# A change to a kernel

A Trainium2 kernel in Tile for eight cores. Each change is traced through the code before it is run; then its result is given, and at the end why.

## The inputs

From the reference program:

~~~python
D_MODEL = 1024
BATCH = 1
SEQ = 512
DEPTH = 1
GRID_W = 64
CTX_LEN = 256
RET_W = D_MODEL // 2
RET_HEADS = 4
RET_HEAD_DIM = RET_W // RET_HEADS
RET_CHUNK = 128
ROPE_BASE = 10000.0
ROPE_FREQS = RET_HEAD_DIM // 4
FNET_W = D_MODEL // 4
FNET_GROUPS = 4
FNET_GROUP_DIM = FNET_W // FNET_GROUPS
GMLP_W = D_MODEL // 4
GMLP_GROUPS = 4
GMLP_GROUP_DIM = GMLP_W // GMLP_GROUPS
GMLP_CHUNK = 128
N_BRANCH = 3
D_FF = 4 * D_MODEL
EPS = 1e-6
IN_W = 4 * RET_W + FNET_W + 2 * GMLP_W + N_BRANCH * D_MODEL
IN_SPLITS = (RET_W, 2 * RET_W, 3 * RET_W, 4 * RET_W, 4 * RET_W + FNET_W,
             4 * RET_W + FNET_W + GMLP_W, 4 * RET_W + FNET_W + 2 * GMLP_W)
kernel_name = "hybrid_retention_fourier_sgu_prefix_dit"
_first_inputs = setup_float32
_narrow_inputs = setup_float32
~~~

## The kernel

This version passes the check below. Parts that the changes do not touch are left out, as marked.

~~~python
import numpy as np
import ml_dtypes
from concourse import mybir
import concourse.bass as bass
from concourse.masks import make_identity
from concourse.libnrt import PhysicalAddress, get_dma_mask_from_physical, logical_to_physical_core_id
from concourse.kernels.custom_comms.operand import DstId, remote_transfer
BF = mybir.dt.bfloat16
F32 = mybir.dt.float32
ACT = mybir.ActivationFunctionType
ALU = mybir.AluOpType
AX = mybir.AxisListType
C8 = ("core_a", "core_b", "hbm")
GROUPS = [list(range(8))]
EPS = 1e-6
def input_shard_spec():
    ab = ("core_b", "hbm")
    return {
        "x": (None, "core_a", None),
        "ctx": (None, "core_a", None),
        "c": (None, C8),
        "c_ctx": (C8,),
# ... lines 23 to 34 left out
def _tables():
# ... lines 36 to 66 left out
    for pp in range(2):
# ... lines 68 to 73 left out
    rope = rope.astype(ml_dtypes.bfloat16)
    return rope, shared[:, 144:400].astype(ml_dtypes.bfloat16), per.astype(ml_dtypes.bfloat16), sel.astype(ml_dtypes.bfloat16)
def kernel(tc, ins, outs):
    nc = tc.nc
    V, S, P, T, Y = nc.vector, nc.scalar, nc.gpsimd, nc.tensor, nc.sync
# ... lines 79 to 84 left out
    with ExitStack() as es:
# ... lines 86 to 88 left out
        def sb(shape, dt, name, tag=None):
            return pool.tile(shape, dt, name=name, tag=tag or name)
        cnt = [0]
        def bank(shape=(128, 512), dt=F32):
            cnt[0] += 1
            return psp.tile(list(shape), dt, name=f"bk{cnt[0]}", tag="bk")
        def after(later, earlier, reason="pace"):
            tc.add_manual_dep(later.ins, earlier.ins.name,
                              mybir.DependencyInfo(mybir.DependencyClass.Sync, mybir.DependencyReason.DATA), reason=reason)
        R1 = sb([128, 8, 32], F32, "R1")
        R2 = sb([128, 8, 32], F32, "R2")
        G = sb([128, 4, 512], BF, "G")
        RX = sb([128, 2, 512], BF, "RX")
        RC = sb([128, 2, 384], BF, "RC")
        RY = [[sb([128, 4, 128], BF, f"RY{a}{i}") for i in range(2)] for a in range(2)]
        H = [[sb([128, 8, 128], BF, f"H{a}{i}") for i in range(2)] for a in range(2)]
        RV = [[sb([128, 8, 128], BF, f"RV{a}{i}") for i in range(2 - a)] for a in range(2)]
        RVh = [sb([128, 8, 64], BF, f"RVh{i}") for i in range(2)]
        OG = [sb([128, 8, 256], BF, f"OG{i}") for i in range(2)]
        cc = es.enter_context(tc.collective(
            replica_groups=GROUPS, sems=20,
            shared_outs=[R1[:], R2[:], G[:], RX[:], RC[:]] + [t[:] for z in (RY, H, RV) for w in z for t in w] + [o[:] for o in OG + RVh]))
        sems = list(cc.sems)
        def gather(dst, src):
            s = sems.pop(0)
            inc = cc.remote_dma_broadcast_einops(dst, src, remote_sem=s, repeat="R p f -> S p R f")
            cc.wait_inc(s, inc, acquire=[dst])
        def p2p(groups, arrived=None):
            used = [None if callable(g) else sems.pop(0) for g in groups]
            for arm in tc.SwitchCoreId([mybir.EngineType.Pool], n=256):
                me = arm.logical % 8
                here = int(arm) % 128
                for g, sem in zip(groups, used):
                    writes, engines = g[:2]
                    todo = []
                    for to, src, dst in writes(me):
                        there = logical_to_physical_core_id(arm.logical - me + to, arm.node_id_4, trn_type="TRN2")
                        todo.append((get_dma_mask_from_physical(here, there), there, src, dst))
                    todo.sort(key=lambda w: w[0].bit_count())
                    taken, out = 0, []
                    for mask, there, src, dst in todo:
                        free = mask & ~taken
                        mine = sum(1 << e for e in [e for e in range(16) if free >> e & 1][:engines])
                        assert mine.bit_count() == engines
                        taken |= mine
                        pa = PhysicalAddress.from_phys(there)
                        out.append(remote_transfer(dst_ids=[DstId(rid=pa.rid, pnc=pa.pnc)], dma_engine_mask=mine,
                                                   remote_sem=sem.sem, src=src, dst=dst))
                    cc.remote_dma_fused(out)
                    if arrived is not None:
                        arrived(sem, me)
            if arrived is None:
                for g, sem in zip(groups, used):
                    cc.wait_inc(sem, g[2], acquire=[g[3]])
        def pair(dst, src):
            return lambda me: [(to, src, dst[:, me // 4]) for to in (me % 4, me % 4 + 4)], 8, 16, dst[:]
        def quad(dst, src):
            return lambda me: [(me - me % 4 + to, src(to), dst[:, me % 4]) for to in range(4)], 4, 16, dst[:]
        def a2a(dst, src):
            s = sems.pop(0)
            inc = cc.remote_dma_broadcast_einops(dst, src, remote_sem=s, rearrange="R p S f -> S p R f")
            cc.wait_inc(s, inc, acquire=[dst])
        cT = sb([128, 2], BF, "cT")
        xs = sb([128, 2, 1024], BF, "xs")
        cs = sb([128, 1, 1024], BF, "cs")
# ... lines 154 to 173 left out
        S.dma_start(out=wm[:, 0:1024], in_=ins["w_mod"][0, :, 0:1024])
        Y.dma_start(out=cT[:, 1:2], in_=ins["c_ctx"][:].rearrange("(p o) -> p o", o=1))
        S.dma_start(out=wm[:, 1024:2048], in_=ins["w_mod"][0, :, 1024:2048])
# ... lines 177 to 183 left out
        q_ = []
        def load(out, in_, dep=None, big=True):
            d = Y.dma_start(out=out, in_=in_)
            if dep is not None:
                after(d, dep)
            elif big and len(q_) >= 2:
                after(d, q_[-2])
            if big:
                q_.append(d)
            return d
        base_b = sb([128, 1], BF, "base_b")
        Y.dma_start(out=base_b[:], in_=per_d[bass.ds(half_, 1), :, 776:777].rearrange("o p f -> p (o f)"))
        ident = sb([128, 128], BF, "ident")
        make_identity(nc, ident[:])
        vrow1 = sb([24, 128], BF, "vrow1")
        vrow2 = sb([56, 128], BF, "vrow2")
        bm = ins["b_mod"][0].rearrange("(j p) -> j p", p=128)
        P.dma_start(out=vrow1[0:16, :], in_=bm[0:16, :])
        P.dma_start(out=vrow1[16:24, :], in_=ins["g_pre_mix"][0].rearrange("(j p) -> j p", p=128))
        lgt = sb([128, 2], BF, "lgt")
        ws = sb([128, 128], BF, "ws")
# ... lines 205 to 207 left out
        def loads(first):
            load(wk[:], win[:, :, bass.ds(hh * 128 + 512, 128)], dep=first)
            load(wv[:], win[:, :, bass.ds(hh * 128 + 1024, 128)])
            load(rope[:], rope_d[bass.ds(half_, 1)].rearrange("o p f -> p (o f)"), big=False)
            load(sh[:], shared_d[:], big=False)
            load(wq[:], win[:, :, bass.ds(hh * 128, 128)])
            load(wfuv[:, :, 0, :], win[:, :, bass.ds(hh * 64 + 2048, 64)], big=False)
            load(wfuv[:, :, 1, :], win[:, :, bass.ds(hh * 64 + 2304, 64)])
            load(wfuv[:, :, 2, :], win[:, :, bass.ds(hh * 64 + 2560, 64)], big=False)
            load(wg[:], win[:, :, bass.ds(hh * 128 + 1536, 128)])
            load(wgt[0][:], win[:, :, bass.ds(hh * 256 + 2816, 256)])
            load(ws[:], ins["sgu_w_s"][0, 0], big=False)
            load(gnr[:], ins["sgu_norm"][:].broadcast_to([128, 64]), big=False)
            load(bsc[:], ins["sgu_b_s"][0, 0].rearrange("(p o) -> p o", o=1), big=False)
# ... lines 222 to 234 left out
        def loads3(first):
            load(wm[:, 4096:6144], ins["w_mod"][0, :, 4096:6144], dep=first)
            load(wo[:], ins["w_out"][0].rearrange("(k p) n -> p k n", p=128))
            load(wup[:, 0:4], wupv[:, 0:4])
        P.dma_start(out=lgt[:], in_=ins["ret_decay_logit"][0].rearrange("a b -> b a").broadcast_to([128, 2]))
        iot = sb([128, 640], F32, "iot", "iot_a")
        P.iota(iot[:], pattern=[[1, 640]], base=-384, channel_multiplier=-1, allow_small_or_imprecise_dtypes=True)
        wu = sb([128, 512], BF, "wu")
        V.memset(wu[:], 0.0)
        epst = sb([128, 1], F32, "epst")
        V.memset(epst[:], EPS)
        one_d = sb([128, 128], BF, "one_d")
        V.memset(one_d[:], 1.0 / 1024.0)
# ... lines 248 to 250 left out
        V.memset(ones[:], 1.0)
        def rsq(out, in_, bias=None):
            if bias is None:
                S.activation(out=out, in_=in_, func=ACT.Ln)
            else:
                S.activation(out=out, in_=in_, func=ACT.Ln, bias=bias)
            S.activation(out=out, in_=out, func=ACT.Exp, scale=-0.5)
        WB = [bank()]
        def warm(n, w=512):
            for _ in range(n):
                T.matmul(WB[0][:, 0:w], lhsT=wu[:, 0:128], rhs=wu[:, 0:w], start=True, stop=True)
        ce = sb([128, 2], F32, "ce")
        cb = sb([128, 2], BF, "cb")
        s1 = sb([128, 32], F32, "s1")
        sA = sb([128, 6], F32, "sA")
        sB = sb([128, 6], F32, "sB")
        rr = sb([128, 6], F32, "rr")
        junk = sb([128, 512], BF, "junk")
        junk2 = sb([128, 512], BF, "junk2")
        def src(t):
            return xs[:, t, :] if t < 2 else cs[:, 0, :]
        def squares(t):
            S.activation(out=junk[:], in_=src(t)[:, 0:512], func=ACT.Square, scale=1.0 / 32.0, accum_out=sA[:, t:t + 1])
            V.scalar_tensor_tensor(out=junk2[:], in0=src(t)[:, 512:1024], scalar=1.0 / 1024.0, in1=src(t)[:, 512:1024],
                                   op0=ALU.mult, op1=ALU.mult, accum_out=sB[:, t:t + 1])
        def rnorm(t):
            c = slice(t, t + 1)
            V.scalar_tensor_tensor(out=sA[:, c], in0=sA[:, c], scalar=EPS, in1=sB[:, c], op0=ALU.add, op1=ALU.add)
            S.activation(out=rr[:, c], in_=sA[:, c], func=ACT.Ln)
            S.activation(out=rr[:, c], in_=rr[:, c], func=ACT.Exp, scale=-0.5)
        dgr = sb([128, 128], BF, "dgr")
        def scale_t(t, a, eng=1):
            d = src(t)[:, a * 512:a * 512 + 512]
            if eng:
                return V.tensor_scalar(out=d, in0=d, scalar1=rr[:, t:t + 1], scalar2=None, op0=ALU.mult)
            return S.activation(out=d, in_=d, func=ACT.Copy, scale=rr[:, t:t + 1])
        def trans(t):
            for k in range(8):
                T.transpose(xb[k // 3][:, k % 3, t * 128:t * 128 + 128], src(t)[:, k * 128:k * 128 + 128], ident[:])
        def stat(t0, t1):
            V.scalar_tensor_tensor(out=sA[:, t0:t1], in0=sA[:, t0:t1], scalar=EPS, in1=sB[:, t0:t1], op0=ALU.add, op1=ALU.add)
        lx = sb([128, 2], F32, "lx")
        la = sb([128, 2], F32, "la")
        lg = sb([128, 2], F32, "lg")
        basef = sb([128, 1], F32, "basef")
        warm(7)
        S.activation(out=ce[:], in_=cT[:], func=ACT.Exp, scale=-1.0)
        V.tensor_scalar(out=ce[:], in0=ce[:], scalar1=1.0, scalar2=None, op0=ALU.add)
        V.reciprocal(out=ce[:], in_=ce[:])
        V.tensor_tensor(out=cb[:], in0=cT[:], in1=ce[:], op=ALU.mult)
        pv = bank([128, 64])
        pm = pv[:, 0:32].rearrange("p (a b) -> p a b", b=2)
        for j in range(16):
            T.matmul(pm[:, j, :], lhsT=wm[:, j * 128:j * 128 + 128], rhs=cb[:], start=True, stop=True)
        loads(S.copy(out=s1[:], in_=pv[:, 0:32]))
        gather(R1[:], s1[:])
        P.tensor_copy(out=basef[:], in_=base_b[:])
        P.tensor_scalar(out=lg[:], in0=lgt[:], scalar1=0.0, scalar2=None, op0=ALU.min)
        P.tensor_scalar(out=lx[:], in0=lg[:], scalar1=2.0, scalar2=None, op0=ALU.mult)
        P.tensor_tensor(out=lx[:], in0=lx[:], in1=lgt[:], op=ALU.subtract)
        squares(0)
        squares(1)
        stat(0, 2)
        warm(4)
        T.matmul(pv[:, 32:56], lhsT=vrow1[:], rhs=ident[0:24, 0:24], start=True, stop=True)
        vT = sb([128, 80], F32, "vT")
        S.copy(out=vT[:, 0:24], in_=pv[:, 32:56])
        rsq(rr[:, 0:2], sA[:, 0:2])
        m1 = sb([128, 32], F32, "m1")
        m1v = m1[:].rearrange("p (a b) -> p a b", b=2)
        scale_t(1, 1, 0)
        S.activation(out=la[:], in_=lx[:], func=ACT.Exp)
        S.activation(out=la[:], in_=la[:], func=ACT.Ln, bias=1.0)
        squares(2)
        scale_t(0, 0)
        scale_t(0, 1)
        scale_t(1, 0)
        V.tensor_reduce(out=m1[:], in_=R1[:].rearrange("p r f -> p f r"), axis=AX.X, op=ALU.add)
        V.tensor_tensor(out=m1v, in0=m1v, in1=vT[:, 0:16].unsqueeze(2).broadcast_to([128, 16, 2]), op=ALU.add)
        V.scalar_tensor_tensor(out=m1v[:, 8:16, :], in0=m1v[:, 8:16, :], scalar=1.0,
                               in1=vT[:, 16:24].unsqueeze(2).broadcast_to([128, 8, 2]), op0=ALU.add, op1=ALU.mult)
        stat(2, 3)
        xb = [bank([128, 3, 256], BF), bank([128, 3, 256], BF), bank([128, 2, 256], BF)]
        warm(4)
        trans(0)
        trans(1)
        warm(3)
        rsq(rr[:, 2:3], sA[:, 2:3])
        hT = sb([128, 8, 256], BF, "hT")
        hcT = sb([128, 8, 128], BF, "hcT")
        nlg = sb([128, 1], F32, "nlg")
        bf_ = sb([128, 1], F32, "bf_")
        bb_ = sb([128, 1], F32, "bb_")
        c2 = sb([128, 1], F32, "c2")
        c3 = sb([128, 1], F32, "c3")
        P.tensor_tensor(out=lg[:], in0=lg[:], in1=la[:], op=ALU.subtract)
        P.tensor_scalar(out=nlg[:], in0=lg[:, 1:2], scalar1=-1.0, scalar2=None, op0=ALU.mult)
        P.tensor_scalar(out=bf_[:], in0=basef[:], scalar1=256.0, scalar2=lg[:, 0:1], op0=ALU.add, op1=ALU.mult)
        P.tensor_scalar(out=bb_[:], in0=basef[:], scalar1=-512.0, scalar2=nlg[:], op0=ALU.add, op1=ALU.mult)
        P.tensor_tensor(out=c2[:], in0=basef[:], in1=nlg[:], op=ALU.mult)
        P.tensor_scalar(out=c3[:], in0=basef[:], scalar1=lg[:, 0:1], scalar2=c2[:], op0=ALU.mult, op1=ALU.subtract)
        ms1 = sb([128, 640], F32, "ms1", "z0")
        P.tensor_scalar(out=ms1[:], in0=iot[:], scalar1=lg[:, 0:1], scalar2=c3[:], op0=ALU.mult, op1=ALU.add)
        ms2 = sb([128, 640], F32, "ms2", "z1")
        def modul(dst, srcp, k, b, eng):
            if eng:
                V.tensor_scalar(out=dst, in0=srcp, scalar1=m1v[:, 8 + k, b:b + 1], scalar2=m1v[:, k, b:b + 1], op0=ALU.mult, op1=ALU.add)
            else:
                S.activation(out=dst, in_=srcp, func=ACT.Identity, scale=m1v[:, 8 + k, b:b + 1], bias=m1v[:, k, b:b + 1])
        KC = (3, 0, 4, 5, 1, 6, 2, 7)
        def hmod(k):
            modul(hT[:, k, :], xb[k // 3][:, k % 3, :], k, 0, k >= 3)
        for k in KC[:5]:
            hmod(k)
        V.tensor_scalar(out=dgr[:], in0=ident[:], scalar1=rr[:, 2:3], scalar2=None, op0=ALU.mult)
        for k in KC[5:]:
            hmod(k)
        V.scalar_tensor_tensor(out=ms2[:], in0=iot[:], scalar=nlg[:], in1=ms1[:], op0=ALU.mult, op1=ALU.min)
        KT = bank([128, 256])
        VB = bank([128, 2, 128])
        for k in KC:
            T.matmul(KT[:], lhsT=wk[:, k, :], rhs=hT[:, k, :], start=(k == 3), stop=(k == 7))
        CK = (4, 0, 5, 1, 6, 2, 7, 3)
        cbk = [bank([128, 4, 128]) for _ in range(2)]
        for k in CK:
            T.matmul(cbk[k // 4][:, k % 4, :], lhsT=src(2)[:, k * 128:k * 128 + 128], rhs=dgr[:], start=True, stop=True)
        def vproj(t):
            for k in KC:
                T.matmul(VB[:, t, :], lhsT=hT[:, k, t * 128:t * 128 + 128], rhs=wv[:, k, :], start=(k == 3), stop=(k == 7))
        def hcmod(k):
            modul(hcT[:, k, :], cbk[k // 4][:, k % 4, :], k, 1, k >= 4)
        KX = sb([128, 512], BF, "KX")
        CX = sb([128, 384], BF, "CX")
        M = sb([128, 640], BF, "M")
        MC = sb([128, 384], BF, "MC")
        E1 = sb([128, 384], BF, "E1")
        E2 = sb([128, 384], BF, "E2")
        DK = 128.0 ** -0.5
# ... lines 389 to 391 left out
        ks = sb([128, 256], BF, "ks")
        S.activation(out=ks[:], in_=KT[:], func=ACT.Copy, scale=DK)
        kr = sb([128, 256], BF, "kr")
        kt = sb([128, 256], BF, "kt")
        RK = bank([128, 256])
        T.matmul(RK[:], lhsT=rot, rhs=ks[:], start=True, stop=True)
        vproj(0)
        vproj(1)
        for k in (0, 1, 2, 3):
            hcmod(k)
        V.tensor_tensor(out=kr[:], in0=ks[:], in1=cosf, op=ALU.mult)
        hcmod(4)
        V.tensor_tensor(out=kt[:], in0=RK[:], in1=sinf, op=ALU.mult)
        V.tensor_tensor(out=KX[:, 0:256], in0=kr[:], in1=kt[:], op=ALU.add)
        for k in (5, 6, 7):
            hcmod(k)
        kxw = S.copy(out=KX[:, 256:512], in_=VB[:].rearrange("p t n -> p (t n)"))
        p2p([pair(RX, KX[:])])
        QB = bank([128, 256])
        for k in range(8):
            T.matmul(QB[:], lhsT=wq[:, k, :], rhs=hT[:, k, :], start=(k == 0), stop=(k == 7))
        qs = sb([128, 256], BF, "qs")
        S.copy(out=qs[:], in_=QB[:])
        CB = bank([128, 2, 128])
        for k in CK:
            T.matmul(CB[:, 0, :], lhsT=wk[:, k, :], rhs=hcT[:, k, :], start=(k == 4), stop=(k == 3))
        for k in CK:
            T.matmul(CB[:, 1, :], lhsT=hcT[:, k, :], rhs=wv[:, k, :], start=(k == 4), stop=(k == 3))
        RQ = bank([128, 256])
        T.matmul(RQ[:], lhsT=rot, rhs=qs[:], start=True, stop=True)
        FB = bank([128, 2, 64])
        for t in range(2):
            for k in range(8):
                T.matmul(FB[:, t, :], lhsT=hT[:, k, t * 128:t * 128 + 128], rhs=wfuv[:, k, 0, :], start=(k == 0), stop=(k == 7))
        qr = sb([128, 256], BF, "qr")
        qt = sb([128, 256], BF, "qt")
        S.activation(out=E1[:], in_=iot[:, 256:640], func=ACT.Exp, scale=lg[:, 0:1], bias=bf_[:])
        V.tensor_tensor(out=qr[:], in0=qs[:], in1=cosf, op=ALU.mult)
        fxw = V.tensor_copy(out=CX[:, 256:384], in_=FB[:].rearrange("p t n -> p (t n)"))
        S.activation(out=CX[:, 0:128], in_=CB[:, 0, :], func=ACT.Copy, scale=DK)
        cxw = S.copy(out=CX[:, 128:256], in_=CB[:, 1, :])
        p2p([pair(RC, CX[:])])
        loads1(fxw)
        V.tensor_tensor(out=qt[:], in0=RQ[:], in1=sinf, op=ALU.mult)
        V.tensor_tensor(out=qr[:], in0=qr[:], in1=qt[:], op=ALU.add)
        S.activation(out=M[:], in_=ms2[:], func=ACT.Exp, bias=c2[:])
        S.activation(out=E2[:], in_=iot[:, 256:640], func=ACT.Exp, scale=nlg[:], bias=bb_[:])
        P.tensor_tensor(out=MC[:], in0=E1[:], in1=E2[:], op=ALU.add)
        UB = bank([128, 256])
        def uproj(c):
            for k in range(8):
                T.matmul(UB[:, 128 * c:128 + 128 * c], lhsT=hT[:, k, c * 128:c * 128 + 128],
                         rhs=wfuv[:, k, 1:3, :].rearrange("p b n -> p (b n)"), start=(k == 0), stop=(k == 7))
        uproj(0)
# ... lines 446 to 448 left out
        GC = 2.0 * 0.7978845608028654
        V.tensor_scalar(out=ux[:], in0=UB[:], scalar1=-8.0, scalar2=None, op0=ALU.max)
        V.scalar_tensor_tensor(out=uvg[:], in0=ux[:], scalar=GC * 0.044715, in1=ux[:], op0=ALU.mult, op1=ALU.mult)
        V.scalar_tensor_tensor(out=uvg[:], in0=uvg[:], scalar=GC, in1=ux[:], op0=ALU.add, op1=ALU.mult)
        pr = sb([128, 6, 256], BF, "pr")
        def scores(j2):
            b = bank([128, 2, 256])
            for jj in range(2):
                lhs = RX[:, j2, jj * 128:jj * 128 + 128] if j2 < 2 else RC[:, jj, 0:128]
                T.matmul(b[:, jj, :], lhsT=lhs, rhs=qr[:], start=True, stop=True)
            return b
        def masked(j2, b):
            for jj in range(2):
                j = 2 * j2 + jj
                mk = M[:, 384 - 128 * j:640 - 128 * j] if j < 4 else MC[:, 128 - 128 * (j - 4):384 - 128 * (j - 4)]
                V.tensor_tensor(out=pr[:, j, :], in0=b[:, jj, :], in1=mk, op=ALU.mult)
        b0 = scores(0)
        b1 = scores(1)
        b2 = scores(2)
        UG = bank([128, 256])
        for k in range(8):
            T.matmul(UG[:], lhsT=wg[:, k, :], rhs=hT[:, k, :], start=(k == 0), stop=(k == 7))
        wst = sb([128, 128], BF, "wst")
        bw = bank([128, 128], BF)
        T.transpose(bw[:], ws[:], ident[:])
        th = sb([128, 256], F32, "th")
        gx = sb([128, 256], F32, "gx")
        b0s = sb([128, 2, 256], BF, "b0s")
        S.copy(out=b0s[:], in_=b0[:])
        S.activation(out=uvg[:], in_=uvg[:], func=ACT.Exp, scale=-1.0)
        S.activation(out=uvg[:], in_=uvg[:], func=ACT.Ln, bias=1.0)
        S.activation(out=uvg[:], in_=uvg[:], func=ACT.Exp, scale=-1.0)
        masked(1, b1)
        masked(2, b2)
        V.tensor_scalar(out=gx[:], in0=UG[:], scalar1=-40.0, scalar2=None, op0=ALU.max)
        S.copy(out=wst[:], in_=bw[:])
        V.tensor_tensor(out=uvg[:], in0=uvg[:], in1=ux[:], op=ALU.mult)
        uv = uvg[:].rearrange("p (c x n) -> p c x n", c=2, x=2)
        sv = sb([128, 2], F32, "sv")
        for c in range(2):
            V.scalar_tensor_tensor(out=junk2[:, 0:64], in0=uv[:, c, 1, :], scalar=1.0 / 64.0, in1=uv[:, c, 1, :],
                                   op0=ALU.mult, op1=ALU.mult, accum_out=sv[:, c:c + 1])
        S.activation(out=th[:], in_=gx[:], func=ACT.Exp, scale=-1.0)
        S.activation(out=th[:], in_=th[:], func=ACT.Ln, bias=1.0)
        rsq(sv[:], sv[:], epst[:])
        GB_, GZ, GS = {}, {}, {}
        def gate_mm(i, a):
            b = GB_[i, a] = bank([128, 2, 128])
            for m in range(2):
                for k in range(8):
                    T.matmul(b[:, m, :], lhsT=wgt[i][:, k, m * 128:m * 128 + 128],
                             rhs=hT[:, k, :].rearrange("p (h a t) -> p a h t", h=4, a=2)[:, a], start=(k == 0), stop=(k == 7))
        def gate_clamp(i, a):
            z = GZ[i, a] = sb([128, 2, 128], F32, f"gz{i}{a}")
            V.tensor_scalar(out=z[:], in0=GB_[i, a][:], scalar1=-40.0, scalar2=None, op0=ALU.max)
        def gate_act(which):
            for w in which:
                S.activation(out=GZ[w][:], in_=GZ[w][:], func=ACT.Exp, scale=-1.0)
            for w in which:
                S.activation(out=GZ[w][:], in_=GZ[w][:], func=ACT.Ln, bias=1.0)
            for w in which:
                GS[w] = sb([128, 2, 128], BF, f"gs{w[0]}{w[1]}")
                S.activation(out=GS[w][:], in_=GZ[w][:], func=ACT.Exp, scale=-1.0)
        gate_mm(0, 0)
        fsv = RC[:, :, 256:384].rearrange("p f (t n) -> p f t n", t=2)
        fe = sb([128, 2, 64], F32, "fe")
        fd = sb([128, 2, 64], BF, "fd")
# ... lines 516 to 521 left out
        P.tensor_tensor(out=fe[:], in0=fsv[:, 0], in1=fsv[:, 1], op=ALU.add)
        P.tensor_tensor(out=fd[:], in0=fsv[:, 0], in1=fsv[:, 1], op=ALU.subtract)
        P.tensor_tensor(out=f02[:, 0, :], in0=fe[:, 0, :], in1=fe[:, 1, :], op=ALU.add)
        P.tensor_tensor(out=f02[:, 1, :], in0=fe[:, 0, :], in1=fe[:, 1, :], op=ALU.subtract)
# ... lines 526 to 528 left out
        P.tensor_copy(out=bscf[:], in_=bsc[:])
        OT = bank([128, 256])
        for j in (2, 3, 4, 5, 0, 1):
            T.matmul(OT[:], lhsT=RX[:, j // 2, 256 + (j % 2) * 128:384 + (j % 2) * 128] if j < 4 else RC[:, j - 4, 128:256], rhs=pr[:, j, :], start=(j == 2), stop=(j == 1))
        pk = sb([128, 512], BF, "pk")
        FP = bank([64, 4, 128])
        T.matmul(FP[:, 1, :], lhsT=fd[:, 0, :], rhs=per[:, 128:256], start=True, stop=False)
        T.matmul(FP[:, 1, :], lhsT=fd[:, 1, :], rhs=per[:, 512:640], start=False, stop=True)
        T.matmul(FP[:, 3, :], lhsT=fd[:, 0, :], rhs=per[:, 384:512], start=True, stop=False)
        T.matmul(FP[:, 3, :], lhsT=fd[:, 1, :], rhs=per[:, 640:768], start=False, stop=True)
        T.matmul(FP[:, 0, :], lhsT=f02[:, 0, :], rhs=per[:, 0:128], start=True, stop=True)
        T.matmul(FP[:, 2, :], lhsT=f02[:, 1, :], rhs=per[:, 256:384], start=True, stop=True)
        osq = sb([128, 256], BF, "osq")
        S.activation(out=osq[:], in_=OT[:], func=ACT.Square)
        MS = bank([128, 256])
        T.matmul(MS[:], lhsT=one_h[:], rhs=osq[:], start=True, stop=True)
        fp = sb([64, 4, 128], BF, "fp")
        S.copy(out=fp[:], in_=FP[:])
        S.activation(out=th[:], in_=th[:], func=ACT.Exp, scale=-1.0)
        ro = sb([128, 256], F32, "ro")
        S.activation(out=ro[:], in_=MS[:], func=ACT.Ln, bias=epst[:])
        S.activation(out=ro[:], in_=ro[:], func=ACT.Exp, scale=-0.5)
        SG = bank([128, 2, 64])
        for c in range(2):
            T.matmul(SG[:, c, :], lhsT=wst[:], rhs=vn[:, c, :], start=True, stop=True)
        gate_mm(1, 0)
        ST = bank([128, 256], BF)
        for c in range(2):
            V.scalar_tensor_tensor(out=su[:, c, :], in0=SG[:, c, :], scalar=bscf[:], in1=uv[:, c, 0, :], op0=ALU.add, op1=ALU.mult)
            T.transpose(ST[64:128, c * 128:c * 128 + 128], su[:, c, :], ident[:])
        FO = bank([64, 4, 64])
        T.matmul(FO[:], lhsT=sh[0:64, 128:192], rhs=fp[:, :, 0:64], start=True, stop=False)
        T.matmul(FO[:], lhsT=sh[0:64, 192:256], rhs=fp[:, :, 64:128], start=False, stop=True)
        V.tensor_tensor(out=gx[:], in0=gx[:], in1=th[:], op=ALU.mult)
        V.tensor_tensor(out=gx[:], in0=OT[:], in1=gx[:], op=ALU.mult)
        V.tensor_copy(out=pk[64:128, 256:512], in_=ST[64:128, :])
        S.copy(out=pk[0:64, 256:512].rearrange("p (j r) -> p r j", r=4), in_=FO[:])
        pkw = V.tensor_tensor(out=pk[:, 0:256], in0=gx[:], in1=ro[:], op=ALU.mult)
        p2p([quad(G, lambda to: pk[:])])
        loads3(pkw)
        J = sb([128, 4, 32], F32, "J")
        for g in range(2):
            P.tensor_tensor(out=J[:, g, :], in0=ident[:, 64 * g:64 * g + 32], in1=ident[:, 64 * g + 32:64 * g + 64], op=ALU.add)
        P.tensor_tensor(out=J[:, 0, :], in0=J[:, 0, :], in1=J[:, 1, :], op=ALU.add)
        for g in range(1, 4):
            P.tensor_copy(out=J[:, g, :], in_=J[:, 0, :])
        gate_clamp(1, 0)
# ... lines 576 to 592 left out
        BM = {}
        def branches(a):
            BA, BB, BC = BM[a] = bank([128, 2, 128]), bank([128, 2, 128]), bank([128, 2, 128])
            def tok(ap):
                return ap.rearrange("p (h a t) -> p a h t", h=4, a=2)[:, a]
            for m in range(2):
                mm = slice(m * 128, m * 128 + 128)
                for h in range(4):
                    T.matmul(BB[:, m, :], lhsT=wbc[0:64, h, mm], rhs=tok(G[0:64, h, 256:512]), start=(h == 0), stop=(h == 3))
                    T.matmul(BC[:, m, :], lhsT=wbc[64:128, h, mm], rhs=tok(G[64:128, h, 256:512]), start=(h == 0), stop=(h == 3))
            for m in range(2):
                mm = slice(m * 128, m * 128 + 128)
                for h in range(4):
                    T.matmul(BA[:, m, :], lhsT=wa[:, h, mm], rhs=tok(G[:, h, 0:256]), start=(h == 0), stop=(h == 3))
        def merge(a):
            BA, BB, BC = BM[a]
            V.tensor_tensor(out=mb[a][:], in0=BB[:], in1=GS[1, a][:], op=ALU.mult)
            V.tensor_tensor(out=mc[a][:], in0=BC[:], in1=GS[2, a][:], op=ALU.mult)
            V.tensor_tensor(out=mb[a][:], in0=mb[a][:], in1=mc[a][:], op=ALU.add)
            V.tensor_tensor(out=ma[a][:], in0=BA[:], in1=GS[0, a][:], op=ALU.mult)
            V.tensor_tensor(out=mg[a][:], in0=mb[a][:], in1=ma[a][:], op=ALU.add)
# ... lines 614 to 619 left out
        S.copy(out=s2[:], in_=pm2[:, 0:32])
        S.copy(out=vT[:, 24:80], in_=pm2[:, 64:120])
        gather(R2[:], s2[:])
        def yx(a, pp):
            return quad(RY[a][pp], lambda to: ddy[a][pp][:, to].rearrange("p q t -> p (q t)"))
        def yproj(a, pp):
            for q2 in range(2):
                b = bank([128, 2, 4, 32])
                for qq in range(2):
                    ct = 2 * (2 * q2 + qq) + pp
                    for m in range(2):
                        T.matmul(b[:, qq].rearrange("p s t -> p (s t)"), lhsT=wo[:, m, ct * 128:ct * 128 + 128],
                                 rhs=mg[a][:, m, :], start=(m == 0), stop=(m == 1))
                w = S.copy(out=ddy[a][pp][:, :, 2 * q2:2 * q2 + 2, :].rearrange("p s q t -> p q s t"), in_=b[:])
            return w
# ... lines 635 to 642 left out
        V.tensor_reduce(out=m2[:], in_=R2[:].rearrange("p r f -> p f r"), axis=AX.X, op=ALU.add)
        V.tensor_tensor(out=m2[:], in0=m2[:], in1=vT[:, 24:56], op=ALU.add)
        def nat(ap):
            return ap.rearrange("p (q b) -> p b q", b=2)
        def st(ap):
            return ap.rearrange("p (b q) -> p b q", b=2)
        gg1 = sb([128, 8], F32, "gg1")
        V.tensor_tensor(out=st(gg1[:]), in0=nat(m2[:, 0:8]), in1=nat(vT[:, 56:64]), op=ALU.mult)
        def bc_t(v, n):
            return v.unsqueeze(1).broadcast_to([128, n, 32])
        def bc_c(v):
            return v.unsqueeze(2).broadcast_to([128, v.shape[1], 32])
        def two(shape, dt, name):
            return [sb(shape, dt, f"{name}{a}") for a in range(2)]
# ... lines 657 to 660 left out
        MST = [None, None]
# ... lines 662 to 664 left out
        def upbias():
            ubp = bank([128, 4])
            for f in range(4):
                for k in range(8):
                    T.matmul(ubp[:, f:f + 1], lhsT=wup[:, k, f * 128:f * 128 + 128], rhs=sh2[:, k:k + 1], start=(k == 0), stop=(k == 7))
            S.copy(out=ub[:], in_=ubp[:])
        GPB = bank([128, 512], BF)
        def gains0a():
            T.transpose(GPB[0:8, 0:128], gg2[:], ident[:])
        def gains0b():
            S.copy(out=ggT[:], in_=GPB[0:8, 0:128])
        def gains1():
            GB = bank([128, 256])
            for pp in range(2):
                T.matmul(GB[:, pp * 128:pp * 128 + 128], lhsT=selt[:, pp, :], rhs=ggT[:], start=True, stop=True)
            S.copy(out=grow[:], in_=GB[:])
        def yfold(a):
            for pp in range(2):
                t4 = slice(4 * pp, 4 * pp + 4)
                YB = bank([128, 128])
                YBv = YB[:].rearrange("p (q t) -> p q t", q=4)
                for r in range(4):
                    T.matmul(YB[:], lhsT=ident[:], rhs=RY[a][pp][:, r, :], start=(r == 0), stop=(r == 3))
                S.activation(out=sq[a][:, t4, :], in_=YBv, func=ACT.Square)
                ybs.append((a, t4, YBv))
        def ygain(a):
            for a_, t4, YBv in ybs:
                if a_ == a:
                    V.tensor_tensor(out=yg[a][:, t4, :], in0=YBv, in1=bc_c(gg1[:, t4]), op=ALU.mult)
        ybs = []
        def ystat(a):
            MST[a] = bank([128, 2, 32])
            for sl in range(8):
                T.matmul(MST[a][:, 0, :], lhsT=one_d[:], rhs=sq[a][:, sl, :], start=(sl == 0), stop=(sl == 7))
        def ystat2(a):
            rsq_(MST[a][:, 0, :], ry[a], a)
        def rsq_(src_, dst, a):
            S.activation(out=re_[a][:], in_=src_, func=ACT.Ln, bias=epst[:])
            S.activation(out=dst[:], in_=re_[a][:], func=ACT.Exp, scale=-0.5)
        def resid(a):
            resid1(a)
            resid2(a)
        def resid1(a):
            V.tensor_tensor(out=yg[a][:], in0=yg[a][:], in1=bc_t(ry[a][:], 8), op=ALU.mult)
            V.tensor_tensor(out=x1b[a][:].rearrange("p (b q) t -> p b q t", b=2), in0=yg[a][:].rearrange("p (b q) t -> p b q t", b=2),
                            in1=xoT[:, :, 32 * a:32 * a + 32].rearrange("p (q b) t -> p b q t", b=2), op=ALU.add)
        def resid2(a):
            S.activation(out=sqx[a][:], in_=x1b[a][:], func=ACT.Square)
            V.tensor_tensor(out=hx[a][:], in0=x1b[a][:], in1=bc_c(sc2[:]), op=ALU.mult)
        def xstat(a):
            for sl in range(8):
                T.matmul(MST[a][:, 1, :], lhsT=one_d[:], rhs=sqx[a][:, sl, :], start=(sl == 0), stop=(sl == 7))
            rsq_(MST[a][:, 1, :], rx[a], a)
        def send(a):
            for pp in range(2):
                t4 = slice(4 * pp, 4 * pp + 4)
                w = V.tensor_tensor(out=h2[a][:, t4, :], in0=hx[a][:, t4, :], in1=bc_t(rx[a][:], 4), op=ALU.mult)
                gather(H[a][pp][:], h2[a][:, t4, :].rearrange("p q t -> p (q t)"))
            return w
        x1t = two([128, 256], BF, "x1t")
        XTs = {}
        def residt(a):
            XT = XTs[a] = bank([128, 256], BF)
            for pp in range(2):
                for q in range(4):
                    T.transpose(XT[32 * q:32 * q + 32, pp * 128:pp * 128 + 128], x1b[a][:, 4 * pp + q, :], ident[:])
        def residc(a):
            V.tensor_copy(out=x1t[a][:], in_=XTs[a][:])
# ... lines 733 to 738 left out
        S.copy(out=xoT[:], in_=bxo[:])
# ... lines 740 to 745 left out
        V.scalar_tensor_tensor(out=st(sc2[:]), in0=nat(m2[:, 16:24]), scalar=1.0, in1=nat(vT[:, 64:72]), op0=ALU.add, op1=ALU.mult)
        sh2 = sb([128, 8], BF, "sh2")
        V.tensor_copy(out=sh2[:], in_=m2[:, 8:16])
        gg2 = sb([128, 8], BF, "gg2")
        V.tensor_tensor(out=gg2[:], in0=m2[:, 24:32], in1=vT[:, 72:80], op=ALU.mult)
        resid(0)
        gains0a()
        warm(3)
        xstat(0)
        send(0)
        gains0b()
        warm(1)
        yfold(1)
        gains1()
# ... lines 760 to 765 left out
        def finish_norm():
            xstat(1)
            lasth = send(1)
            load(wdn[:], ins["w_down"][0].rearrange("(k p) n -> p k n", p=128), dep=lasth)
            residc(0)
        ar = sb([128, 2, 4, 256], BF, "ar")
        aa = sb([128, 2, 4, 256], BF, "aa")
        def up(a, hook=None):
            UPB = [bank([128, 2, 256]) for _ in range(2)]
            for pp in range(2):
                for q in range(4):
                    if hook and pp == 0 and q == 1:
                        hook()
                    for f in range(4):
                        T.matmul(UPB[f // 2][:, f % 2, :], lhsT=wup[:, 2 * q + pp, f * 128:f * 128 + 128],
                                 rhs=H[a][pp][:, :, 32 * q:32 * q + 32], start=(pp == 0 and q == 0 and f % 2 == 0),
                                 stop=(pp == 1 and q == 3), skip_group_check=True)
            for f in range(4):
                S.activation(out=ar[:, a, f, :], in_=UPB[f // 2][:, f % 2, :], func=ACT.Relu, bias=ub[:, f:f + 1])
                V.tensor_tensor(out=aa[:, a, f, :], in0=ar[:, a, f, :], in1=ar[:, a, f, :], op=ALU.mult)
        dda = [[sb([128, 8, 4, 32], BF, f"dda{a}{pp}") for pp in range(2 - a)] for a in range(2)]
        ddh = [sb([128, 8, 2, 32], BF, f"ddh{i}") for i in range(2)]
        ssz = sb([128, 2, 2], F32, "ssz")
        gz_ = two([128, 256], F32, "gz")
        rze = sb([128, 2], F32, "rze")
        rz = sb([128, 2], F32, "rz")
        oo = two([128, 256], BF, "oo")
        def down(a, pp, q2):
            last = (a, pp, q2) == (1, 1, 1)
            b = None if last else bank([128, 2, 8, 32])
            for qq in range(2):
                ct = 2 * (2 * q2 + qq) + pp
                if last:
                    h_ = bank([128, 8, 32])
                    for f in range(4):
                        T.matmul(h_[:].rearrange("p s t -> p (s t)"), lhsT=wdn[:, f, ct * 128:ct * 128 + 128], rhs=aa[:, a, f, :],
                                 start=(f == 0), stop=(f == 3))
                    S.copy(out=ddh[q2][:, :, qq, :], in_=h_[:])
                    continue
                for f in range(4):
                    T.matmul(b[:, qq].rearrange("p s t -> p (s t)"), lhsT=wdn[:, f, ct * 128:ct * 128 + 128], rhs=aa[:, a, f, :],
                             start=(f == 0), stop=(f == 3))
            if (a, pp) == (1, 1):
                dst = ddh[q2][:].rearrange("p s q t -> p q s t")
            else:
                dst = dda[a][pp][:, :, 2 * q2:2 * q2 + 2, :].rearrange("p s q t -> p q s t")
            if q2 == 0:
                V.tensor_copy(out=dst, in_=b[:])
            elif not last:
                S.copy(out=dst, in_=b[:])
            if (a, pp) == (1, 1):
                a2a(RVh[q2][:], ddh[q2][:].rearrange("p s q t -> p s (q t)"))
            elif q2:
                a2a(RV[a][pp][:], dda[a][pp][:].rearrange("p s q t -> p s (q t)"))
        Y2s = {}
        def fold_mm(a, pp, qs):
            if (a, pp) not in Y2s:
                Y2s[a, pp] = bank([128, 128])
            Y2 = Y2s[a, pp]
            for r in range(8):
                for q in qs:
                    piece = RVh[q // 2][:, r, 32 * (q % 2):32 * (q % 2) + 32] if (a, pp) == (1, 1) else RV[a][pp][:, r, 32 * q:32 * q + 32]
                    T.matmul(Y2[32 * q:32 * q + 32, :], lhsT=piece, rhs=ident[:], start=(r == 0), stop=(r == 7))
        def fold_ev(a, pp):
            Y2 = Y2s[a, pp]
            S.activation(out=junk[:, 0:128], in_=Y2[:], func=ACT.Square, scale=1.0 / 32.0, accum_out=ssz[:, a, pp:pp + 1])
            V.tensor_tensor(out=gz_[a][:, pp * 128:pp * 128 + 128], in0=Y2[:], in1=grow[:, pp * 128:pp * 128 + 128], op=ALU.mult)
        def fold(a, pp):
            fold_mm(a, pp, range(4))
            fold_ev(a, pp)
        def zstat(a):
            ZB = bank([128, 1])
            for pp in range(2):
                T.matmul(ZB[:], lhsT=J[:].rearrange("p a b -> p (a b)"), rhs=ssz[:, a, pp:pp + 1], start=(pp == 0), stop=(pp == 1))
            S.activation(out=rze[:, a:a + 1], in_=ZB[:], func=ACT.Ln, bias=epst[:])
            S.activation(out=rz[:, a:a + 1], in_=rze[:, a:a + 1], func=ACT.Exp, scale=-0.5)
        def fin(a):
            V.scalar_tensor_tensor(out=oo[a][:], in0=gz_[a][:], scalar=rz[:, a:a + 1], in1=x1t[a][:], op0=ALU.mult, op1=ALU.add)
            p2p([(lambda me: [(0, oo[a][:], OG[a][:, me, :])], 8)],
                lambda sem, me: cc.wait_inc(sem, 64, acquire=[OG[a][:]]) if me == 0 else None)
            with tc.If(pid == 0):
                for q in range(4):
                    Y.dma_start(
                        out=outs[0][0, :, 256 * q:256 * q + 256].rearrange("(r a t) n -> a t r n", r=8, a=2)[a],
                        in_=OG[a][32 * q:32 * q + 32])
        up(0, finish_norm)
        residt(1)
        up(1)
        residc(1)
        for pp in range(2):
# ... lines 856 to 872 left out
~~~

## The check

Each version is built for the chip and then run in the instruction-level simulator with its race detector on. The run must end, and the outputs must be finite and agree with the reference within bounds. A version can fail by a data race, a semaphore race, a deadlock, NaN or inf, wrong values, a read of memory that it has not written, or a refusal by the build. The simulator fills memory that was never written with NaN and refuses most reads of bytes that still belong to an earlier tile. Tile gives a tile its slot at its first write; tiles of one tag take their slots in the order in which the code first writes them, while other ready work may be reordered; a deadlock over slots is found when the kernel is built. The race detector takes semaphore waits and drains, with what follows from them, as order. Queue order serves between TensorE's matmuls and transposes, except in the row-tile case below; on another engine it does not order a compute instruction's write after an earlier compute instruction's read, whatever the distance. It also counts as data races, when nothing orders them, two engines on one PSUM bank and 32-partition quadrant, reads included; two matmuls from different row tiles of one tiling mode into one bank and quadrant; and two Pool instructions in which different Q7 cores both read or both write the same 16 partitions, the cores being counted from each operand's start partition. A wait on an engine's compute instruction covers its earlier compute instructions. Most reads of SBUF or PSUM bytes last written under another tensor's name are refused, padding included.

## Change 1, to the kernel above

~~~diff
--- before.py
+++ after.py
@@ -95,7 +95,7 @@
         def after(later, earlier, reason="pace"):
             tc.add_manual_dep(later.ins, earlier.ins.name,
                               mybir.DependencyInfo(mybir.DependencyClass.Sync, mybir.DependencyReason.DATA), reason=reason)
-        R1 = sb([128, 8, 32], F32, "R1")
+        R1 = sb([128, 9, 32], F32, "R1")
         R2 = sb([128, 8, 32], F32, "R2")
         G = sb([128, 4, 512], BF, "G")
         RX = sb([128, 2, 512], BF, "RX")
@@ -107,7 +107,7 @@
         OG = [sb([128, 8, 256], BF, f"OG{i}") for i in range(2)]
         cc = es.enter_context(tc.collective(
             replica_groups=GROUPS, sems=20,
-            shared_outs=[R1[:], R2[:], G[:], RX[:], RC[:]] + [t[:] for z in (RY, H, RV) for w in z for t in w] + [o[:] for o in OG + RVh]))
+            shared_outs=[R1[:, 0:8], R2[:], G[:], RX[:], RC[:]] + [t[:] for z in (RY, H, RV) for w in z for t in w] + [o[:] for o in OG + RVh]))
         sems = list(cc.sems)
         def gather(dst, src):
             s = sems.pop(0)
@@ -273,27 +273,16 @@
             S.activation(out=junk[:], in_=src(t)[:, 0:512], func=ACT.Square, scale=1.0 / 32.0, accum_out=sA[:, t:t + 1])
             V.scalar_tensor_tensor(out=junk2[:], in0=src(t)[:, 512:1024], scalar=1.0 / 1024.0, in1=src(t)[:, 512:1024],
                                    op0=ALU.mult, op1=ALU.mult, accum_out=sB[:, t:t + 1])
-        def rnorm(t):
-            c = slice(t, t + 1)
-            V.scalar_tensor_tensor(out=sA[:, c], in0=sA[:, c], scalar=EPS, in1=sB[:, c], op0=ALU.add, op1=ALU.add)
-            S.activation(out=rr[:, c], in_=sA[:, c], func=ACT.Ln)
-            S.activation(out=rr[:, c], in_=rr[:, c], func=ACT.Exp, scale=-0.5)
-        dgr = sb([128, 128], BF, "dgr")
-        def scale_t(t, a, eng=1):
-            d = src(t)[:, a * 512:a * 512 + 512]
-            if eng:
-                return V.tensor_scalar(out=d, in0=d, scalar1=rr[:, t:t + 1], scalar2=None, op0=ALU.mult)
-            return S.activation(out=d, in_=d, func=ACT.Copy, scale=rr[:, t:t + 1])
-        def trans(t):
-            for k in range(8):
-                T.transpose(xb[k // 3][:, k % 3, t * 128:t * 128 + 128], src(t)[:, k * 128:k * 128 + 128], ident[:])
-        def stat(t0, t1):
-            V.scalar_tensor_tensor(out=sA[:, t0:t1], in0=sA[:, t0:t1], scalar=EPS, in1=sB[:, t0:t1], op0=ALU.add, op1=ALU.add)
+            V.tensor_scalar(out=sB[:, t:t + 1], in0=sB[:, t:t + 1], scalar1=EPS, scalar2=None, op0=ALU.add)
+        junk3 = sb([128, 1024], BF, "junk3")
+        dgr = [sb([128, 128], BF, f"dgr{t}") for t in range(3)]
+        def diag(t):
+            V.tensor_scalar(out=dgr[t][:], in0=ident[:], scalar1=rr[:, t:t + 1], scalar2=None, op0=ALU.mult)
         lx = sb([128, 2], F32, "lx")
         la = sb([128, 2], F32, "la")
         lg = sb([128, 2], F32, "lg")
         basef = sb([128, 1], F32, "basef")
-        warm(7)
+        warm(8)
         S.activation(out=ce[:], in_=cT[:], func=ACT.Exp, scale=-1.0)
         V.tensor_scalar(out=ce[:], in0=ce[:], scalar1=1.0, scalar2=None, op0=ALU.add)
         V.reciprocal(out=ce[:], in_=ce[:])
@@ -303,39 +292,37 @@
         for j in range(16):
             T.matmul(pm[:, j, :], lhsT=wm[:, j * 128:j * 128 + 128], rhs=cb[:], start=True, stop=True)
         loads(S.copy(out=s1[:], in_=pv[:, 0:32]))
-        gather(R1[:], s1[:])
+        gather(R1[:, 0:8], s1[:])
+        squares(0)
+        squares(1)
+        warm(4)
+        T.matmul(pv[:, 32:56], lhsT=vrow1[:], rhs=ident[0:24, 0:24], start=True, stop=True)
+        warm(1)
+        vT = sb([128, 80], F32, "vT")
+        for t in range(2):
+            S.activation(out=rr[:, t:t + 1], in_=sA[:, t:t + 1], func=ACT.Ln, bias=sB[:, t:t + 1])
+        S.copy(out=vT[:, 0:24], in_=pv[:, 32:56])
+        S.activation(out=rr[:, 0:2], in_=rr[:, 0:2], func=ACT.Exp, scale=-0.5)
+        P.tensor_copy(out=R1[:, 8, 0:16].rearrange("p (a b) -> p a b", b=2), in_=vT[:, 0:8].unsqueeze(2).broadcast_to([128, 8, 2]))
+        P.tensor_scalar(out=R1[:, 8, 16:32].rearrange("p (a b) -> p a b", b=2), in0=vT[:, 8:16].unsqueeze(2).broadcast_to([128, 8, 2]),
+                        scalar1=1.0, scalar2=None, op0=ALU.add)
+        S.activation(out=junk3[:], in_=cs[:, 0, :], func=ACT.Square, scale=1.0 / 32.0, accum_out=sA[:, 2:3])
+        m1 = sb([128, 32], F32, "m1")
+        m1v = m1[:].rearrange("p (a b) -> p a b", b=2)
         P.tensor_copy(out=basef[:], in_=base_b[:])
         P.tensor_scalar(out=lg[:], in0=lgt[:], scalar1=0.0, scalar2=None, op0=ALU.min)
         P.tensor_scalar(out=lx[:], in0=lg[:], scalar1=2.0, scalar2=None, op0=ALU.mult)
         P.tensor_tensor(out=lx[:], in0=lx[:], in1=lgt[:], op=ALU.subtract)
-        squares(0)
-        squares(1)
-        stat(0, 2)
-        warm(4)
-        T.matmul(pv[:, 32:56], lhsT=vrow1[:], rhs=ident[0:24, 0:24], start=True, stop=True)
-        vT = sb([128, 80], F32, "vT")
-        S.copy(out=vT[:, 0:24], in_=pv[:, 32:56])
-        rsq(rr[:, 0:2], sA[:, 0:2])
-        m1 = sb([128, 32], F32, "m1")
-        m1v = m1[:].rearrange("p (a b) -> p a b", b=2)
-        scale_t(1, 1, 0)
-        S.activation(out=la[:], in_=lx[:], func=ACT.Exp)
-        S.activation(out=la[:], in_=la[:], func=ACT.Ln, bias=1.0)
-        squares(2)
-        scale_t(0, 0)
-        scale_t(0, 1)
-        scale_t(1, 0)
+        diag(0)
+        diag(1)
+        xb = [bank([128, 2, 256]) for _ in range(4)]
+        for k in range(8):
+            for t in range(2):
+                T.matmul(xb[k // 2][:, k % 2, t * 128:t * 128 + 128], lhsT=xs[:, t, k * 128:k * 128 + 128], rhs=dgr[t][:],
+                         start=True, stop=True)
         V.tensor_reduce(out=m1[:], in_=R1[:].rearrange("p r f -> p f r"), axis=AX.X, op=ALU.add)
-        V.tensor_tensor(out=m1v, in0=m1v, in1=vT[:, 0:16].unsqueeze(2).broadcast_to([128, 16, 2]), op=ALU.add)
-        V.scalar_tensor_tensor(out=m1v[:, 8:16, :], in0=m1v[:, 8:16, :], scalar=1.0,
-                               in1=vT[:, 16:24].unsqueeze(2).broadcast_to([128, 8, 2]), op0=ALU.add, op1=ALU.mult)
-        stat(2, 3)
-        xb = [bank([128, 3, 256], BF), bank([128, 3, 256], BF), bank([128, 2, 256], BF)]
-        warm(4)
-        trans(0)
-        trans(1)
-        warm(3)
-        rsq(rr[:, 2:3], sA[:, 2:3])
+        V.tensor_tensor(out=m1v[:, 8:16, :], in0=m1v[:, 8:16, :], in1=vT[:, 16:24].unsqueeze(2).broadcast_to([128, 8, 2]), op=ALU.mult)
+        warm(1)
         hT = sb([128, 8, 256], BF, "hT")
         hcT = sb([128, 8, 128], BF, "hcT")
         nlg = sb([128, 1], F32, "nlg")
@@ -343,6 +330,21 @@
         bb_ = sb([128, 1], F32, "bb_")
         c2 = sb([128, 1], F32, "c2")
         c3 = sb([128, 1], F32, "c3")
+        ms2 = sb([128, 640], F32, "ms2", "z1")
+        def modul(dst, srcp, k, b, eng):
+            if eng:
+                V.tensor_scalar(out=dst, in0=srcp, scalar1=m1v[:, 8 + k, b:b + 1], scalar2=m1v[:, k, b:b + 1], op0=ALU.mult, op1=ALU.add)
+            else:
+                S.activation(out=dst, in_=srcp, func=ACT.Identity, scale=m1v[:, 8 + k, b:b + 1], bias=m1v[:, k, b:b + 1])
+        KC = (3, 0, 4, 5, 1, 6, 2, 7)
+        def hmod(k):
+            modul(hT[:, k, :], xb[k // 2][:, k % 2, :], k, 0, k >= 3)
+        for k in KC:
+            hmod(k)
+        rsq(rr[:, 2:3], sA[:, 2:3], epst[:])
+        S.activation(out=la[:], in_=lx[:], func=ACT.Exp)
+        S.activation(out=la[:], in_=la[:], func=ACT.Ln, bias=1.0)
+        diag(2)
         P.tensor_tensor(out=lg[:], in0=lg[:], in1=la[:], op=ALU.subtract)
         P.tensor_scalar(out=nlg[:], in0=lg[:, 1:2], scalar1=-1.0, scalar2=None, op0=ALU.mult)
         P.tensor_scalar(out=bf_[:], in0=basef[:], scalar1=256.0, scalar2=lg[:, 0:1], op0=ALU.add, op1=ALU.mult)
@@ -351,21 +353,6 @@
         P.tensor_scalar(out=c3[:], in0=basef[:], scalar1=lg[:, 0:1], scalar2=c2[:], op0=ALU.mult, op1=ALU.subtract)
         ms1 = sb([128, 640], F32, "ms1", "z0")
         P.tensor_scalar(out=ms1[:], in0=iot[:], scalar1=lg[:, 0:1], scalar2=c3[:], op0=ALU.mult, op1=ALU.add)
-        ms2 = sb([128, 640], F32, "ms2", "z1")
-        def modul(dst, srcp, k, b, eng):
-            if eng:
-                V.tensor_scalar(out=dst, in0=srcp, scalar1=m1v[:, 8 + k, b:b + 1], scalar2=m1v[:, k, b:b + 1], op0=ALU.mult, op1=ALU.add)
-            else:
-                S.activation(out=dst, in_=srcp, func=ACT.Identity, scale=m1v[:, 8 + k, b:b + 1], bias=m1v[:, k, b:b + 1])
-        KC = (3, 0, 4, 5, 1, 6, 2, 7)
-        def hmod(k):
-            modul(hT[:, k, :], xb[k // 3][:, k % 3, :], k, 0, k >= 3)
-        for k in KC[:5]:
-            hmod(k)
-        V.tensor_scalar(out=dgr[:], in0=ident[:], scalar1=rr[:, 2:3], scalar2=None, op0=ALU.mult)
-        for k in KC[5:]:
-            hmod(k)
-        V.scalar_tensor_tensor(out=ms2[:], in0=iot[:], scalar=nlg[:], in1=ms1[:], op0=ALU.mult, op1=ALU.min)
         KT = bank([128, 256])
         VB = bank([128, 2, 128])
         for k in KC:
@@ -373,7 +360,7 @@
         CK = (4, 0, 5, 1, 6, 2, 7, 3)
         cbk = [bank([128, 4, 128]) for _ in range(2)]
         for k in CK:
-            T.matmul(cbk[k // 4][:, k % 4, :], lhsT=src(2)[:, k * 128:k * 128 + 128], rhs=dgr[:], start=True, stop=True)
+            T.matmul(cbk[k // 4][:, k % 4, :], lhsT=src(2)[:, k * 128:k * 128 + 128], rhs=dgr[2][:], start=True, stop=True)
         def vproj(t):
             for k in KC:
                 T.matmul(VB[:, t, :], lhsT=hT[:, k, t * 128:t * 128 + 128], rhs=wv[:, k, :], start=(k == 3), stop=(k == 7))
@@ -403,6 +390,7 @@
         hcmod(4)
         V.tensor_tensor(out=kt[:], in0=RK[:], in1=sinf, op=ALU.mult)
         V.tensor_tensor(out=KX[:, 0:256], in0=kr[:], in1=kt[:], op=ALU.add)
+        V.scalar_tensor_tensor(out=ms2[:], in0=iot[:], scalar=nlg[:], in1=ms1[:], op0=ALU.mult, op1=ALU.min)
         for k in (5, 6, 7):
             hcmod(k)
         kxw = S.copy(out=KX[:, 256:512], in_=VB[:].rearrange("p t n -> p (t n)"))
@@ -419,7 +407,7 @@
             T.matmul(CB[:, 1, :], lhsT=hcT[:, k, :], rhs=wv[:, k, :], start=(k == 4), stop=(k == 3))
         RQ = bank([128, 256])
         T.matmul(RQ[:], lhsT=rot, rhs=qs[:], start=True, stop=True)
-        FB = bank([128, 2, 64])
+        FB = bank([128, 4, 64])
         for t in range(2):
             for k in range(8):
                 T.matmul(FB[:, t, :], lhsT=hT[:, k, t * 128:t * 128 + 128], rhs=wfuv[:, k, 0, :], start=(k == 0), stop=(k == 7))
@@ -427,7 +415,7 @@
         qt = sb([128, 256], BF, "qt")
         S.activation(out=E1[:], in_=iot[:, 256:640], func=ACT.Exp, scale=lg[:, 0:1], bias=bf_[:])
         V.tensor_tensor(out=qr[:], in0=qs[:], in1=cosf, op=ALU.mult)
-        fxw = V.tensor_copy(out=CX[:, 256:384], in_=FB[:].rearrange("p t n -> p (t n)"))
+        fxw = V.tensor_copy(out=CX[:, 256:384], in_=FB[:, 0:2].rearrange("p t n -> p (t n)"))
         S.activation(out=CX[:, 0:128], in_=CB[:, 0, :], func=ACT.Copy, scale=DK)
         cxw = S.copy(out=CX[:, 128:256], in_=CB[:, 1, :])
         p2p([pair(RC, CX[:])])
@@ -469,8 +457,8 @@
         for k in range(8):
             T.matmul(UG[:], lhsT=wg[:, k, :], rhs=hT[:, k, :], start=(k == 0), stop=(k == 7))
         wst = sb([128, 128], BF, "wst")
-        bw = bank([128, 128], BF)
-        T.transpose(bw[:], ws[:], ident[:])
+        bw = FB[:, 2:4].rearrange("p t n -> p (t n)")
+        T.matmul(bw, lhsT=ws[:], rhs=ident[:], start=True, stop=True)
         th = sb([128, 256], F32, "th")
         gx = sb([128, 256], F32, "gx")
         b0s = sb([128, 2, 256], BF, "b0s")
@@ -481,7 +469,7 @@
         masked(1, b1)
         masked(2, b2)
         V.tensor_scalar(out=gx[:], in0=UG[:], scalar1=-40.0, scalar2=None, op0=ALU.max)
-        S.copy(out=wst[:], in_=bw[:])
+        S.copy(out=wst[:], in_=bw)
         V.tensor_tensor(out=uvg[:], in0=uvg[:], in1=ux[:], op=ALU.mult)
         uv = uvg[:].rearrange("p (c x n) -> p c x n", c=2, x=2)
         sv = sb([128, 2], F32, "sv")
@@ -566,7 +554,7 @@
         pkw = V.tensor_tensor(out=pk[:, 0:256], in0=gx[:], in1=ro[:], op=ALU.mult)
         p2p([quad(G, lambda to: pk[:])])
         loads3(pkw)
-        J = sb([128, 4, 32], F32, "J")
+        J = sb([128, 4, 32], BF, "J")
         for g in range(2):
             P.tensor_tensor(out=J[:, g, :], in0=ident[:, 64 * g:64 * g + 32], in1=ident[:, 64 * g + 32:64 * g + 64], op=ALU.add)
         P.tensor_tensor(out=J[:, 0, :], in0=J[:, 0, :], in1=J[:, 1, :], op=ALU.add)
@@ -785,7 +773,7 @@
                 V.tensor_tensor(out=aa[:, a, f, :], in0=ar[:, a, f, :], in1=ar[:, a, f, :], op=ALU.mult)
         dda = [[sb([128, 8, 4, 32], BF, f"dda{a}{pp}") for pp in range(2 - a)] for a in range(2)]
         ddh = [sb([128, 8, 2, 32], BF, f"ddh{i}") for i in range(2)]
-        ssz = sb([128, 2, 2], F32, "ssz")
+        ssz = sb([128, 2, 2], BF, "ssz")
         gz_ = two([128, 256], F32, "gz")
         rze = sb([128, 2], F32, "rze")
         rz = sb([128, 2], F32, "rz")
@@ -828,7 +816,8 @@
                     T.matmul(Y2[32 * q:32 * q + 32, :], lhsT=piece, rhs=ident[:], start=(r == 0), stop=(r == 7))
         def fold_ev(a, pp):
             Y2 = Y2s[a, pp]
-            S.activation(out=junk[:, 0:128], in_=Y2[:], func=ACT.Square, scale=1.0 / 32.0, accum_out=ssz[:, a, pp:pp + 1])
+            with nc.allow_low_precision(reason="one rounding of the sum of squares"):
+                S.activation(out=junk[:, 0:128], in_=Y2[:], func=ACT.Square, scale=1.0 / 32.0, accum_out=ssz[:, a, pp:pp + 1])
             V.tensor_tensor(out=gz_[a][:, pp * 128:pp * 128 + 128], in0=Y2[:], in1=grow[:, pp * 128:pp * 128 + 128], op=ALU.mult)
         def fold(a, pp):
             fold_mm(a, pp, range(4))
~~~

### Trace

1. The diff, hunk by hunk.
 - R1 grows from [128, 8, 32] to [128, 9, 32] F32; `shared_outs` names `R1[:, 0:8]`.
 - `rnorm`, `scale_t`, `trans` and `stat` go; `squares` adds EPS to sB; new SBUF tiles are junk3 (2048 bytes per partition) and three dgr (256 each, one before).
 - warm(7) becomes warm(8); the gather targets `R1[:, 0:8]`.
 - Pool fills R1 row 8 from vT; the context square sum moves to one ScalarE instruction.
 - xb becomes four F32 banks, filled by matmuls against diagonals; `hmod` indexes k // 2, k % 2.
 - The la chain, diag(2) and the ms2 write move later.
 - FB becomes [128, 4, 64]; bw becomes its columns 2:4, written by a matmul.
 - J and ssz become BF, with `allow_low_precision` around the accumulation.

2. R1. The gather's source is [128, 32] and its destination `R1[:, 0:8]` is [128, 8, 32], so eight ranks fill rows 0 to 7, 256 floats of the 288 per partition. Row 8 begins at float 256. Does anything write it before the reduce over r = 0..8? `P.tensor_copy(out=R1[:, 8, 0:16]...` covers floats 0..15 and `P.tensor_scalar(out=R1[:, 8, 16:32]...` covers 16..31, both under R1's own name. Peers write rows 0 to 7 only, so no remote write meets Pool's bytes. The reduce reads both parts: Tile orders it after Pool, and `cc.wait_inc(s, inc, acquire=[dst])` covers rows 0 to 7. Closed.

3. Are the values of row 8 right? pm has f = 2j + b. Entry j = 0..7 receives vT[:, j] for both b; entry j = 8..15 receives vT[:, j] + 1. After the reduce, m1 is the gathered sum plus bias, plus 1 in the upper half. The upper half is then multiplied by vT[:, 16:24]. That is (scale + bias + 1) * g, equal to the removed pair of instructions. The Pool operands are SBUF, their zero step is in a free dim, and all start at partition 0, so each Q7 core keeps its own partitions. vT[:, 0:24] is written by `S.copy(out=vT[:, 0:24], in_=pv[:, 32:56])` earlier in the code.

4. Statistics. For t = 0, sA holds the first half of the row's squares over 1024, and sB the second half plus EPS. ScalarE computes `func(scale * in + bias)`, so Ln gets sA + sB + EPS, with sB a [128, 1] column. The loop does t = 0 and t = 1, then one Exp takes both columns. For t = 2, junk3 takes all 1024 elements with scale 1/32, sA[:, 2:3] is the whole mean square, and `rsq(rr[:, 2:3], sA[:, 2:3], epst[:])` supplies EPS. Column 2 of sB is never read, so leaving it unwritten is harmless. The in-place EPS addition follows accum_out on the same engine; the Trainium skill, VectorE page, warns that the pipeline drain does not protect such a read, but Tile traces the dependency and emits the semaphore.

5. The xb matmuls. For k = 0, t = 0: lhsT = xs[:, 0, 0:128] is tokens by channels and rhs = dgr[0], so output [channel, token] is x times rr of that token. For k = 3, t = 1 it lands in xb[1], row 1, columns 128..255; for k = 7, t = 1 in xb[3], row 1. Each xb is 2 * 256 * 4 = 2048 bytes, exactly one bank. Every matmul is its own start/stop group on fresh columns, so clearing the bank's written bits for a later group loses nothing already finished. xs is no longer scaled in place, but the product contains the factor once. The lines that fill xoT are left out; nothing printed reads xs again after these matmuls.

6. Do two engines now meet in one xb bank? k = 2 is ScalarE and k = 3 is VectorE, and both are in xb[1]; formerly k // 3 kept them apart. The Trainium skill, PSUM page, says even read against read collides. The two reads are of one tile, and Tile's bank tracking serializes any same-bank pair of two engines within a tensor. KC issues k = 3 first, and k = 2 then waits for it. VectorE does not wait for k = 2 before k = 3, so no cycle arises. The cost is time only.

7. PSUM slots. The pool's buffer line is left out; PSUM has eight banks. First writes go WB, pv, xb[0..3], KT, cbk[1], which is eight. cbk[0] can take pv, last read by the vT copy. RK, VB, QB and CB follow the hmods, which need only xb, m1 and the gather. None of those readers waits on a later bank. Closed.

8. FB and bw. FB is 1024 bytes of one bank. Is the transposing matmul ordered against `fxw`, which reads FB[:, 0:2]? Same tile, same bank, so Tile makes the matmul wait. Its start flag clears bits after both FB groups ended, and the data in 0:2 stay. out = ws.T in F32, legal for ScalarE to read. FB now lives to the wst copy: WB, FB, UB, b0, b1, b2, UG are seven, one fewer than would be held with a separate bw. ScalarE reaches that copy through b0 and the uvg Exps, none waiting on gate_mm. No deadlock here.

9. Moved work. la, then lg, nlg, c3 and ms1 on Pool, run after the hmods; lx precedes la. ms2 reads nlg and ms1 after KX's sum and is written before M reads it. Other users of tags z0 and z1 are in left-out lines, if any. diag(2) follows rsq for column 2, and cbk follows diag(2).

10. J and ssz. Both operands of the ZB matmul are now BF, so the types agree. J holds only 0 and 1, exact in BF. ssz is rounded once; about 2^-9 relative, halved by the -0.5 power. The accumulation is inside `nc.allow_low_precision`, answering the builder's check. Two-byte columns start at element-aligned addresses in SBUF. Likewise rr rounded in dgr gives a similar small relative error.

11. Space: junk3 adds 2048 bytes, dgr 512, R1 128, while J and ssz shrink; the total cannot be formed from the printed lines.

12. Weighing: no fault was found. The riskiest new access is the ScalarE and VectorE pair on xb[1], closed by Tile's same-bank ordering on one tile, with the partial shared AP of R1 next, closed by the disjoint rows. Remaining doubt is SBUF space and the builder's acceptance of the partial AP. The forecast is that the version passes.

Verdict before the run: it passes the check (chance of passing: 85 in 100).

### Result

The version passed the check.

## Why change 1 passed

A near version read memory that it had not written, or went out of bounds:

~~~text
concourse.bass_interp.WorkerFailure: Worker process crashed during simulation: 3 (exit code 1), 4 (exit code 1), 5 (exit code 1)
Worker 3 raised RuntimeError: Attempt to read data for sbuf tensor la_199 (id: 75) accessed memory that's uninitialized
(The other workers' errors are in this exception's `raised`, and on stderr.)
~~~

From that version to this one:

~~~diff
--- before.py
+++ after.py
@@ -331,12 +331,4 @@
         c2 = sb([128, 1], F32, "c2")
         c3 = sb([128, 1], F32, "c3")
-        P.tensor_tensor(out=lg[:], in0=lg[:], in1=la[:], op=ALU.subtract)
-        P.tensor_scalar(out=nlg[:], in0=lg[:, 1:2], scalar1=-1.0, scalar2=None, op0=ALU.mult)
-        P.tensor_scalar(out=bf_[:], in0=basef[:], scalar1=256.0, scalar2=lg[:, 0:1], op0=ALU.add, op1=ALU.mult)
-        P.tensor_scalar(out=bb_[:], in0=basef[:], scalar1=-512.0, scalar2=nlg[:], op0=ALU.add, op1=ALU.mult)
-        P.tensor_tensor(out=c2[:], in0=basef[:], in1=nlg[:], op=ALU.mult)
-        P.tensor_scalar(out=c3[:], in0=basef[:], scalar1=lg[:, 0:1], scalar2=c2[:], op0=ALU.mult, op1=ALU.subtract)
-        ms1 = sb([128, 640], F32, "ms1", "z0")
-        P.tensor_scalar(out=ms1[:], in0=iot[:], scalar1=lg[:, 0:1], scalar2=c3[:], op0=ALU.mult, op1=ALU.add)
         ms2 = sb([128, 640], F32, "ms2", "z1")
         def modul(dst, srcp, k, b, eng):
@@ -354,4 +346,12 @@
         S.activation(out=la[:], in_=la[:], func=ACT.Ln, bias=1.0)
         diag(2)
+        P.tensor_tensor(out=lg[:], in0=lg[:], in1=la[:], op=ALU.subtract)
+        P.tensor_scalar(out=nlg[:], in0=lg[:, 1:2], scalar1=-1.0, scalar2=None, op0=ALU.mult)
+        P.tensor_scalar(out=bf_[:], in0=basef[:], scalar1=256.0, scalar2=lg[:, 0:1], op0=ALU.add, op1=ALU.mult)
+        P.tensor_scalar(out=bb_[:], in0=basef[:], scalar1=-512.0, scalar2=nlg[:], op0=ALU.add, op1=ALU.mult)
+        P.tensor_tensor(out=c2[:], in0=basef[:], in1=nlg[:], op=ALU.mult)
+        P.tensor_scalar(out=c3[:], in0=basef[:], scalar1=lg[:, 0:1], scalar2=c2[:], op0=ALU.mult, op1=ALU.subtract)
+        ms1 = sb([128, 640], F32, "ms1", "z0")
+        P.tensor_scalar(out=ms1[:], in0=iot[:], scalar1=lg[:, 0:1], scalar2=c3[:], op0=ALU.mult, op1=ALU.add)
         KT = bank([128, 256])
         VB = bank([128, 2, 128])
~~~

The easiest place to break was the moved decay chain. The change lowers the two ScalarE writes of `la` to below the hmod loop: `S.activation(out=la[:], in_=lx[:], func=ACT.Exp)` and the `ACT.Ln` after it. Their Pool reader is `P.tensor_tensor(out=lg[:], in0=lg[:], in1=la[:], op=ALU.subtract)`. It stays correct because this version prints that subtract, and the chain down to `ms1`, after both activations and `diag(2)`. The language rule is that Tile derives dependencies from the accesses as the code traces them, so the subtract becomes a read after the `Ln` and waits for it.

The near version differs only in place: the same Pool lines stand before `ms2 = sb(...)`, ahead of the writes. There `la` has no earlier writer, so no wait on one can arise. Worker 3's message names `la_199` as uninitialized, which fits this read directly.

The other new orders hold too. Row 8 of `R1` is written by two Pool instructions before `tensor_reduce`, while `gather(R1[:, 0:8], s1[:])` fills and acquires rows 0 to 7. `ms2` is written after `ms1` and `nlg` and before `M` reads it.

On a chip. No chip run of this version is shown, and a pass in the simulator leaves that open.

The trace in hindsight. Step 9 decided it: "la, then lg, nlg, c3 and ms1 on Pool" is the order the near version lacks, though it closes without quoting the subtract or saying that a reader printed first would find `la` unwritten.

Step 8 is false in "one fewer than would be held with a separate bw". With a separate bw, FB would be free after `fxw`, leaving WB, UB, b0, b1, b2, UG and bw: seven as well.

Step 5 is false in "The lines that fill xoT are left out": `S.copy(out=xoT[:], in_=bxo[:])` is printed, and only the lines that write `bxo` are left out.

The result settles the two doubts of step 12, SBUF space and acceptance of `R1[:, 0:8]`. Step 7 rested on the left-out buffer line of the PSUM pool, step 11 on a total that cannot be formed.

To carry over. When a change moves the instructions that write a tile, check that every reader of the value they leave is also printed after the write it needs, since Tile orders a read only behind writes already traced.
